# A change to a kernel

A Trainium2 kernel in Tile. Each change is traced through the code before it is run; then its result is given, and at the end why.

## The inputs

From the reference program:

~~~python
D_MODEL = 1024
BATCH = 1
SEQ = 256
DEPTH = 2
GRID_W = 64
CTX_LEN = 256
CHUNK = 128
EPS = 1e-6
ROPE_THETA = 10000.0
N_MOD = 9
A_WIDTH = D_MODEL // 2
A_GROUPS = 8
A_GROUP_DIM = A_WIDTH // A_GROUPS
ATT_HEADS = 8
ATT_KV_HEADS = 2
ATT_GROUP = ATT_HEADS // ATT_KV_HEADS
ATT_HEAD_DIM = (D_MODEL // 2) // ATT_HEADS
ATT_Q = ATT_HEADS * ATT_HEAD_DIM
ATT_KV = ATT_KV_HEADS * ATT_HEAD_DIM
EVEN_IN = 2 * A_WIDTH + ATT_Q + 2 * ATT_KV
EVEN_CAT = A_WIDTH + ATT_Q
ML_HEADS = 8
ML_QK_DIM = (D_MODEL // 2) // ML_HEADS
ML_V_DIM = D_MODEL // ML_HEADS
ML_QK = ML_HEADS * ML_QK_DIM
ML_V = ML_HEADS * ML_V_DIM
CONV_WIDTH = 3
ODD_IN = 2 * ML_QK + 2 * ML_V + 4 * ML_HEADS
FFN_HIDDEN = ((8 * D_MODEL // 3 + 127) // 128) * 128
N_EVEN = (DEPTH + 1) // 2
N_ODD = DEPTH // 2
kernel_name = "hybrid_gmlp_gqa_mlstm_dit_trunk"
_drawn_inputs = setup_inputs
def setup_inputs(seed: int = 0) -> dict:
    key = jax.random.key(seed)
    ks = jax.random.split(key, 24)
    def nrm(k, shape, scale=1.0):
        return jax.random.normal(k, shape, jnp.float32) * scale
    d, f = D_MODEL, FFN_HIDDEN
    gi = nrm(ks[18], (N_ODD, 2, ML_HEADS), 0.1)
    gf = jnp.linspace(3.0, 6.0, ML_HEADS, dtype=jnp.float32) + nrm(ks[19], (N_ODD, 2, ML_HEADS), 0.1)
    ml_gate_b = jnp.stack([gi[:, 0], gf[:, 0], gi[:, 1], gf[:, 1]], axis=1).reshape(N_ODD, 4 * ML_HEADS)
    return {
        "x": nrm(ks[0], (BATCH, SEQ, d)),
        "c": nrm(ks[1], (BATCH, d)),
        "ctx": nrm(ks[2], (BATCH, CTX_LEN, d)),
        "c_ctx": nrm(ks[3], (d,)),
        "mod_w": nrm(ks[4], (DEPTH, d, N_MOD * d), 0.5 * d ** -0.5),
        "mod_b": nrm(ks[5], (DEPTH, N_MOD * d), 0.1),
        "norm_g": 1.0 + nrm(ks[6], (DEPTH, 3, d), 0.1),
        "ffn_w13": nrm(ks[7], (DEPTH, 2, d, 2 * f), d ** -0.5),
        "ffn_w2": nrm(ks[8], (DEPTH, 2, f, d), f ** -0.5),
        "ab_w_in": nrm(ks[9], (N_EVEN, d, EVEN_IN), d ** -0.5),
        "ab_gate_norm_g": 1.0 + nrm(ks[10], (N_EVEN, A_WIDTH), 0.1),
        "ab_spatial_w": nrm(ks[11], (N_EVEN, A_GROUPS, CHUNK, CHUNK), CHUNK ** -0.5),
        "ab_spatial_b": 1.0 + nrm(ks[12], (N_EVEN, A_GROUPS, CHUNK), 0.1),
        "ab_q_norm_g": 1.0 + nrm(ks[13], (N_EVEN, ATT_HEAD_DIM), 0.1),
        "ab_k_norm_g": 1.0 + nrm(ks[14], (N_EVEN, ATT_HEAD_DIM), 0.1),
        "ab_w_out": nrm(ks[15], (N_EVEN, EVEN_CAT, d), EVEN_CAT ** -0.5),
        "ml_w_in": nrm(ks[16], (N_ODD, d, ODD_IN), d ** -0.5),
        "ml_conv_w": nrm(ks[17], (N_ODD, CONV_WIDTH, 2 * ML_QK), CONV_WIDTH ** -0.5),
        "ml_gate_b": ml_gate_b,
        "ml_out_norm_g": 1.0 + nrm(ks[20], (N_ODD, ML_V), 0.1),
        "ml_w_out": nrm(ks[21], (N_ODD, ML_V, d), ML_V ** -0.5),
        "final_norm_g": 1.0 + nrm(ks[22], (d,), 0.1),
    }
def setup_inputs(seed=0):
    import zlib
    import numpy as np
    out = dict(_drawn_inputs(seed))
    spreads = {}
    factors = {'ab_gate_norm_g': 3.298,
     'ab_spatial_b': 3.44,
     'ab_q_norm_g': 8.0,
     'ab_k_norm_g': 8.0,
     'ml_out_norm_g': 3.347}
    for name, (base, spread) in spreads.items():
        noise = np.random.default_rng([zlib.crc32(name.encode()), seed]).standard_normal(out[name].shape)
        drawn = base * np.exp(spread * noise) if base else spread * noise
        out[name] = jnp.asarray(drawn.astype(out[name].dtype))
    for name, factor in factors.items():
        out[name] = (out[name] * factor).astype(out[name].dtype)
    return out
~~~

## The kernel

This version passes the check below. Parts that the changes do not touch are left out, as marked.

~~~python
from contextlib import ExitStack, nullcontext
import concourse.bass as bass
import concourse.tile as tile
from concourse import mybir
from concourse.masks import make_identity
from concourse._compat import with_exitstack
F32 = mybir.dt.float32
F32R = mybir.dt.float32r
AF = mybir.ActivationFunctionType
ALU = mybir.AluOpType
AX = mybir.AxisListType
PSUM = bass.MemoryType.PSUM
P = 128
D = 1024
KD = D // P
T = 512
HT = 256
FH = 2816
KF = FH // P
EPS = 1e-6
# ... lines 21 to 26 stand in the diff
ONDVE = (((0, 6), (0, 7), (0, 8)), ((1, 0), (1, 1), (1, 2)), ((1, 6), (1, 7), (1, 8)))
STEPS = (
    ("D", "D", "D", "DV", "DVV", "VV", "VV", "V", "VVV", "VV", "VV", "VV", "V"),
    ("V", "V", "V", "VV", "V", "VD", "V", "VD", "VD"),
)
LATROUND = (1, 10)
MIXDIRECT = {1: (10, 11), 4: (12, 13), 7: (14, 15)}
ODDDIRECT = (10, 14, 18)
SOFF = 2
# ... lines 36 to 73 left out
):
# ... lines 75 to 79 left out
    const = ctx.enter_context(tc.tile_pool(name="const", bufs=1))
    zp = ctx.enter_context(tc.tile_pool(name="zp", bufs=1))
    rawp = ctx.enter_context(tc.tile_pool(name="rawp", bufs=4))
# ... lines 83 to 90 left out
    def wraw(src, k0, nk, c0, ncol, p=None):
        raw = (p or rawp).tile([P, 2048], F32, tag="raw", name="raw", bufs=7 if p else 4)
        v = raw[:, : nk * ncol].rearrange("p (k c) -> p k c", c=ncol)
        nc.sync.dma_start(
            out=v,
# ... lines 96 to 105 stand in the diff
    def mm3(ps, ah, al, bh, bl, start, stop):
        pe.matmul(ps, ah, bh, start=start, stop=False)
        pe.matmul(ps, ah, bl, start=False, stop=False)
        pe.matmul(ps, al, bh, start=False, stop=stop)
    def tr(out_ps, in_sb, n=P):
        pe.transpose(out_ps, in_sb, ident[:n, :n])
    def rstd_of(dst, src, scale):
        n = dst.shape[-1]
        dve.tensor_scalar(dst, src, scale, EPS, op0=ALU.mult, op1=ALU.add)
        pool.tensor_tensor(dst, dst, mhalf[: dst.shape[0], :n], op=ALU.pow)
    ident = const.tile([P, P], F32, name="ident")
    make_identity(nc, ident)
# ... lines 118 to 125 left out
    xin = xstack.enter_context(tc.tile_pool(name="xin", bufs=4))
# ... lines 127 to 132 left out
    def load_mod(k):
        raw = xin.tile([P, KD, 2, P], F32, tag="raw", name="mod0", bufs=7)
        for v in range(2):
            nc.sync.dma_start(
                out=raw[:, :, v],
                in_=mod_w[0][:, v * D + k * P : v * D + (k + 1) * P].rearrange("(k p) c -> p k c", p=P),
            )
        return raw
# ... lines 141 to 151 left out
    for l in range(2):
        br = xin.tile([72, P], F32, tag="brows", name="brows", bufs=2)
        nc.sync.dma_start(out=br, in_=mod_b[l].rearrange("(r p) -> r p", p=P))
        brs.append(br)
# ... lines 156 to 159 left out
    def token_tile(t):
        xt = xts[t]
        sq = xin.tile([P, D], F32, tag="raw", name="sq", bufs=7)
# ... lines 163 to 173 left out
        ps = abank("c_ps")
# ... lines 175 to 180 left out
    convw = cols[:, 56:80].rearrange("p (j r) -> p j r", j=3)
# ... lines 182 to 184 left out
        ps = abank("cols_ps")
# ... lines 186 to 191 left out
    def mod_round(k, raw):
        ps = abank("mod_ps")
        for i in range(4):
            for j in range(4):
                kh, v = j // 2, j % 2
                pe.matmul(
                    ps[32 * j : 32 * (j + 1), :P],
                    s_flat[:, 4 * (kh * 4 + i) + SOFF : 4 * (kh * 4 + i) + SOFF + 32],
                    raw[:, kh * 4 + i, v, :],
# ... lines 201 to 205 left out
    def mod_out(k, ps):
# ... lines 207 to 212 left out
        bb = modb[:, 0, k : 2 * KD : KD].unsqueeze(2).to_broadcast([P, 2, 2])
        dve.tensor_tensor(part, pv[:, 0], bb, op=ALU.add)
        dve.tensor_tensor(modT[0][:, k : 2 * KD : KD, :], pv[:, 1], part, op=ALU.add)
    group = {}
    hidp = [None]
    mraw, macc = [None], [None]
    def mod_load(l, r, kh):
        if mraw[0] is None:
            with tc.high_priority(offset=RAWLEAD):
                return wraw(mod_w[l], 4 * kh, 4, r * 512, 512)
        raw = mraw[0]().rearrange("p (k c) -> p k c", c=512)
        nc.sync.dma_start(
            out=raw,
            in_=mod_w[l][512 * kh : 512 * (kh + 1), r * 512 : (r + 1) * 512].rearrange("(k p) c -> p k c", p=P),
        )
        return raw
    def mod_round_dve(l, r):
        nv = 1 if (l, r) >= LATROUND else 2
        r0, n = next((a, b - a) for a, b in GROUPS[l] if a <= r < b)
        m = r - r0
        acc = macc[0](m, nv)
        for kh in range(2):
            raw = mod_load(l, r, kh)
            for k in range(4):
                for v in range(nv):
                    s1 = s_st[:, 4 * kh + k, SOFF + v : SOFF + v + 1]
                    if kh == 0 and k == 0:
                        dve.tensor_scalar(acc[v], raw[:, k], s1, None, op0=ALU.mult)
                    else:
                        dve.scalar_tensor_tensor(acc[v], raw[:, k], s1, acc[v], op0=ALU.mult, op1=ALU.add)
# ... lines 243 to 246 left out
        ps = group["ps"]
        with tc.high_priority(offset=GROUPED) if mraw[0] is None else nullcontext():
# ... lines 249 to 277 left out
    def mod_direct(l, rounds, halves=1):
        n = len(rounds)
        ps = abank("mdir_ps")
        for m, r in enumerate(rounds):
            for kh in range(2):
                raw = mod_load(l, r, kh)
                for j in range(4):
                    c0 = 4 * (4 * kh + j) + SOFF - 2 * m
# ... lines 286 to 322 left out
    def stats_from(acc, half):
        part, last = acc["sum"], acc["last"][half]
        st = abank("st_ps")
        for t in range(2):
            c0 = half * HT + t * P
# ... lines 328 to 341 left out
    def spread(rs):
        bc = abank("bc_ps")
        for t in range(2):
            dg = tmp.tile([P, P], F32, tag="diag", name="diag")
            dve.tensor_scalar(dg, ident, rs[:, t : t + 1], None, op0=ALU.mult)
            pe.matmul(bc[:, t * P : (t + 1) * P], ones, dg, start=True, stop=True)
        return bc
    def norm_z(l, i, half, bc, A, ks, z):
        B = mvec(l, 3 * i)
        sl = slice(half * HT, (half + 1) * HT)
        for k in ks:
# ... lines 353 to 357 left out
            if half == 1 and zctx[0] is not None:
                act.activation(zctx[0][:, k], t, AF.Identity, bias=B[:, k, half : half + 1])
            dve.scalar_tensor_tensor(
# ... lines 361 to 364 left out
                op0=ALU.add,
# ... lines 366 to 368 left out
    def norm_A(A, l, i, ks):
        n = ks.stop - ks.start
        nv = 1 if (l, 2 * (3 * i + 1)) >= LATROUND else 2
        dve.scalar_tensor_tensor(
            A[:, ks, :nv],
            mvec(l, 3 * i + 1)[:, ks, :nv],
            1.0,
            ng[:, l, i, ks].unsqueeze(2).to_broadcast([P, n, nv]),
            op0=ALU.add,
            op1=ALU.mult,
        )
    def new_A(l, i):
        A = tmp.tile([P, KD, 2], F32, tag="normA", name="normA")
        norm_A(A, l, i, slice(0, KD))
        return A
    def resid(acc, d, ps, c0, n, gate):
        for half in range(2):
            a, b = max(c0, half * HT), min(c0 + n, (half + 1) * HT)
            if a >= b:
                continue
            dve.scalar_tensor_tensor(
                hT[:, d, a:b],
                ps[:, a - c0 : b - c0],
# ... lines 392 to 394 left out
                op1=ALU.add,
            )
        if acc is None:
            return
        part = acc["sum"]
        if d == 0:
            act.activation(part[:, c0 : c0 + n], hT[:, d, c0 : c0 + n], AF.Square)
        elif d < KD - 1:
            sq = tmp.tile([P, T], F32, tag="sil", name="sq", bufs=NSIL)
            act.activation(sq[:, :n], hT[:, d, c0 : c0 + n], AF.Square)
            dve.tensor_tensor(part[:, c0 : c0 + n], part[:, c0 : c0 + n], sq[:, :n], op=ALU.add)
        else:
            sq = tmp.tile([P, HT], F32, tag="sil", name="sqlast", bufs=NSIL)
            act.activation(sq[:, :n], hT[:, d, c0 : c0 + n], AF.Square)
            acc["last"][c0 // HT] = sq
    def new_acc():
        return {"sum": tmp.tile([P, T], F32, tag="acc", name="acc", bufs=1), "last": {}}
    class Next:
# ... lines 413 to 415 left out
        def prep(self):
            if self.z is None:
                self.z = new_z(T if self.halves == 2 else T + 2)
                self.A = new_A(self.l, self.i)
        def feature(self, d):
            if self.halves == 2:
                return
            if self.z is None:
                self.prep()
                B = mvec(self.l, 3 * self.i)[:, :, 0:1].to_broadcast([P, KD, 2])
# ... lines 426 to 433 left out
        def half(self, acc, half):
# ... lines 435 to 440 left out
            def scale():
# ... lines 442 to 446 left out
            pend.extend([stats, scale])
    class Final:
# ... lines 449 to 451 left out
        def feature(self, d):
            if self.hg is None:
# ... lines 454 to 462 left out
        def finish(self, acc):
            rs = rstd(stats_from(acc, 0))
            self.turn(1)
            for hf in range(2):
                for t in range(2):
                    o = self.ot[:, hf * 2 + t, :512]
                    if t == 0:
                        act.activation(o, self.ps[hf, t], AF.Copy, scale=rs[:, t : t + 1])
                    else:
                        dve.tensor_scalar(o, self.ps[hf, t], rs[:, t : t + 1], None, op0=ALU.mult)
                    nc.sync.dma_start(out=out[0, t * P : (t + 1) * P, hf * 512 : (hf + 1) * 512], in_=o)
    def ffn(l, i, z, N, parts, nxt, first=None, raw=None, final=None):
        acc = new_acc()
        work = (s for r in (16, 17) for s in mod_round_dve(l, r))
# ... lines 477 to 483 stand in the diff
                sil = tmp.tile([P, T], F32, tag="sil", name="sil", bufs=NSIL)
                act.activation(sil[:, :N], pg[:, :N], AF.Silu)
                dve.tensor_tensor(sil[:, :N], sil[:, :N], pu[:, :N], op=ALU.mult)
                act.copy(hh[:, f], sil[:, :N])
                dve.tensor_tensor(hl[:, f], sil[:, :N], hh[:, f].bitcast(F32), op=ALU.subtract)
            def hidden_raw(f, pg, pu):
                col = hp.tile([P, 2], F32, tag="col", name="col", bufs=2)
                gu = hp.tile([P, 2, HT], F32, tag="gu", name="gu", bufs=2)
                for n, ps in enumerate((pg, pu)):
                    dve.tensor_copy(col[:, n : n + 1], ps[:, HT : HT + 1])
                    dve.tensor_tensor(gu[:, n], ps[:, :HT], raw.bc, op=ALU.mult)
                sil = tmp.tile([P, T], F32, tag="sil", name="sil", bufs=NSIL)
                act.activation(sil[:, :HT], gu[:, 0], AF.Silu, bias=col[:, 0:1])
                dve.scalar_tensor_tensor(sil[:, :HT], gu[:, 1], col[:, 1:2], sil[:, :HT], op0=ALU.add, op1=ALU.mult)
                act.copy(hh[:, f], sil[:, :HT])
                dve.tensor_tensor(hl[:, f], sil[:, :HT], hh[:, f].bitcast(F32), op=ALU.subtract)
            for cc in range(KF // 2):
                if cc == 0 and first is not None:
# ... lines 502 to 504 left out
                if cc == 1 and first is not None:
# ... lines 506 to 510 left out
                if cc == 0:
                    ws = [wsplit(r[:, :, j * P : (j + 1) * P], KD, P) for j in range(2) for r in (rg, ru)]
                    pss = [bank() for _ in range(4)]
                    if raw is not None:
# ... lines 515 to 517 left out
                        for n, (a, k) in enumerate(order):
                            if n in RAWPOKES:
                                poke()
                            mm3(
                                pss[a][:, : HT + 2], ws[a][0][:, k], ws[a][1][:, k],
# ... lines 523 to 527 left out
                    for n, (c0, c1) in enumerate(parts):
# ... lines 529 to 533 left out
                        for a, k in order:
                            if a == 0 and k in POKES:
                                poke()
                            mm3(
                                pss[a][:, c0:c1], ws[a][0][:, k], ws[a][1][:, k],
                                z[0][:, k, c0:c1], z[1][:, k, c0:c1], k == 0, k == KD - 1,
# ... lines 540 to 542 left out
                else:
                    for j in range(2):
                        if cc == 1 and j == 0 and first is not None:
                            continue
                        pss = []
                        for r in (rg, ru):
                            wh, wl = wsplit(r[:, :, j * P : (j + 1) * P], KD, P)
                            ps = abank("ps") if raw is not None and cc == 1 else bank()
                            for k in range(KD):
                                mm3(ps[:, :N], wh[:, k], wl[:, k], z[0][:, k, :N], z[1][:, k, :N], k == 0, k == KD - 1)
                            pss.append(ps)
# ... lines 554 to 558 left out
            for dp in range(KD // 2):
                last = dp == KD // 2 - 1
                for half, (c0, c1) in enumerate([(0, HT), (HT, T)] if last and N == T else [(0, N)]):
                    pss = [bank() for _ in range(2)]
                    for k0, nk in ((0, 8), (8, 7), (15, 7)):
                        if final is not None and last and k0 == 15:
                            final.turn(0)
                        r = wraw(w2[l, i], k0, nk, dp * 256, 256)
                        for j in range(2):
                            wh, wl = wsplit(r[:, :, j * P : (j + 1) * P], nk, P)
                            for k in range(nk):
# ... lines 570 to 572 left out
                                mm3(
                                    pss[j][:, c0:c1], wh[:, k], wl[:, k],
                                    hh[:, kk, c0:c1], hl[:, kk, c0:c1], kk == 0, kk == KF - 1,
                                )
                    for j in range(2):
                        resid(acc, dp * 2 + j, pss[j][:, c0:c1], c0, c1 - c0, gate)
                        if final is not None:
                            final.feature(dp * 2 + j)
                    if last and nxt is not None:
                        nxt.half(acc, half)
            if final is not None:
                final.finish(acc)
    def ffn512(l, i, z, nxt, direct, ondve, first=None):
        acc = new_acc()
        W = w13[l, i]
# ... lines 588 to 596 left out
        with tc.tile_pool(name=f"hid{l}{i}", bufs=1) as hp:
            hidp[0] = hp
            mraw[0] = lambda: hp.tile([P, 2048], F32, tag="q", name="mraw", bufs=2)
            def acc_tiles(m, nv):
                if m % 2:
                    return [tmp.tile([P, T], F32, tag="sil", name="mod_acc", bufs=NSIL) for _ in range(nv)]
                return [hp.tile([P, T], F32, tag="sl", name="mod_acc", bufs=2) for _ in range(nv)]
            macc[0] = acc_tiles
            nh = max(b - a for a, b in CHUNKS)
            hh = hp.tile([P, nh, T], F32R, name="hh")
            hl = hp.tile([P, nh, T], F32R, name="hl")
            lat, ctx = slice(0, HT), slice(HT, T)
            lo4, hi4 = slice(0, 4), slice(4, 8)
            B = {"B11": (lo4, lat), "B21": (hi4, lat), "B22": (hi4, ctx), "T1": (lo4, ctx)}
            mov = {n: (z[0][:, ks, ts], z[1][:, ks, ts]) for n, (ks, ts) in B.items()}
            for n in ("T2", "T3", "T4"):
                mov[n] = tuple(hp.tile([P, 4, HT], F32R, name=f"{n}{p}") for p in "hl")
# ... lines 614 to 621 left out
                zf[name] = rawp.tile([P, KD, HT], F32, tag="raw", name=name, bufs=4)
# ... lines 623 to 641 left out
            def src(cc, u, kh):
                c0 = (1 - u) * FH + cc * 256
# ... lines 644 to 646 left out
            class Pair:
# ... lines 648 to 650 left out
                    r = rawp.tile([P, 2048], F32, tag="raw", name="rsum", bufs=4)
# ... lines 652 to 654 left out
                    r = rawp.tile([P, 2048], F32, tag="raw", name="rpl", bufs=4)
# ... lines 656 to 659 left out
                def split(self, n):
                    raw = self.raw
# ... lines 662 to 689 left out
            def sil_tile(name):
                return hp.tile([P, T], F32, tag="sl", name=name, bufs=2)
# ... lines 692 to 778 left out
            else:
                rg, ru = load_cc(0)
                ws = [wsplit(r[:, :, j * P : (j + 1) * P], KD, P) for j in range(2) for r in (rg, ru)]
# ... lines 782 to 786 left out
                for n, ts in enumerate((lat, ctx)):
# ... lines 788 to 795 left out
                    for a, k in order:
                        if a == 0 and k in POKES:
                            poke()
                        mm3(pss[a][:, ts], ws[a][0][:, k], ws[a][1][:, k], z[0][:, k, ts], z[1][:, k, ts], k == 0, k == KD - 1)
# ... lines 800 to 806 left out
            for ch, (f0, f1) in enumerate(CHUNKS):
                open_pair(pr)
                while cc * 2 < f1:
                    nx = Pair(cc + 1) if (cc + 1) * 2 < f1 else None
                    pair_products(pr, nx, cc * 2 - f0, ahead.pop())
                    ahead.append(False)
# ... lines 813 to 818 left out
                for dp in range(KD // 2):
                    if dp == 3 and ch == 0:
                        pr = Pair(cc)
                    last = ch == len(CHUNKS) - 1 and dp == KD // 2 - 1
                    def load_block(k0, n):
                        if not spare:
                            t = rawp.tile([P, 2048], F32, tag="raw", name="raw2", bufs=4)
                            spare.extend([half_tile(t, 1), half_tile(t, 0)])
                        v = spare.pop()[:, :n]
                        nc.sync.dma_start(
                            out=v,
                            in_=w2[l, i][(f0 + k0) * P : (f0 + k0 + n) * P, dp * 256 : (dp + 1) * 256].rearrange(
# ... lines 831 to 833 left out
                        return wsplit(v, n, 256)
                    pss = [bank() for _ in range(2)]
                    kept = {}
                    for half, ts in enumerate((lat, ctx) if last else (slice(0, T),)):
                        for k0, n in blocks:
# ... lines 839 to 841 left out
                            for j in range(2):
                                cs = slice(j * P, (j + 1) * P)
# ... lines 844 to 856 left out
                        def finish(dp=dp, pss=pss, ts=ts, ch=ch):
                            for j in range(2):
                                resid(acc if ch else None, dp * 2 + j, pss[j][:, ts], ts.start, ts.stop - ts.start, gate)
                        if ch == 0 and dp == 0:
                            late.append(finish)
# ... lines 862 to 870 left out
    def fm_weights(src, c0):
        r = wraw(src, 0, KD, c0, 256)
        return [wsplit(r[:, :, j * P : (j + 1) * P], KD, P) for j in range(2)]
    def fm_body(ws, z, N, consume, between=None):
        for j in range(2):
            wh, wl = ws[j]
            ps = bank()
            for k in range(KD):
                mm3(ps[:, :N], wh[:, k], wl[:, k], z[0][:, k, :N], z[1][:, k, :N], k == 0, k == KD - 1)
                if k == 3 and N == T:
                    yield
                if k == 3 and between is not None:
                    between()
            consume(j, ps[:, :N])
            yield
    def tm_weights(src, c0):
        r = wraw(src, 0, KD, c0, 256)
        return [wsplit(r[:, 4 * s : 4 * s + 4, :], 4, 256) for s in range(2)]
    def tm_tile(ws, t, z, consume, between=None):
        ps = bank()
        o = ps[:, :256]
        sl = slice(t * P, (t + 1) * P)
        for k in range(KD):
            wh, wl = ws[k // 4]
            if between is not None and k == 4:
# ... lines 896 to 901 left out
    def tm_body(ws, z, consume):
        for t in range(4):
            tm_tile(ws, t, z, consume)
            yield
    def stream(chunks):
        ws = chunks[0][0]()
        for n, (_, body) in enumerate(chunks):
            here = ws
            if n + 1 < len(chunks):
                ws = chunks[n + 1][0]()
            yield from body(here)
    def out_proj(load, korder, zh, zl, N, gate, nxt):
        acc = new_acc()
        for q in range(2):
# ... lines 916 to 922 stand in the diff
                def step(a, k):
                    if a not in pss:
                        pss[a] = (bank if a < 2 or N < T or ko == 0 else abank)()[:, : c1 - c0]
                    mm3(
                        pss[a], ws[a][0][:, k], ws[a][1][:, k],
                        zh[:, k, c0:c1], zl[:, k, c0:c1], k == korder[0], k == korder[-1],
                    )
                early = [(a, k) for k in korder[:ko] for a in range(4)]
                if N == T:
# ... lines 932 to 936 left out
                for a in range(4):
# ... lines 938 to 941 left out
                    resid(acc, q * 4 + a, pss[a], c0, c1 - c0, gate)
# ... lines 943 to 947 left out
    def even_mixer(l, z, em, nxt):
        W = ab_w_in[0]
# ... lines 950 to 966 left out
        lo64, hi64 = slice(0, 64), slice(64, 128)
# ... lines 968 to 972 left out
        def ssq_rstd(ps, nh, dst, scale):
# ... lines 974 to 976 left out
            dve.tensor_reduce(dst, sq[:, :n].rearrange("p (h d) -> p h d", d=HD), axis=AX.X, op=ALU.add)
            k = 1.0 / (scale * scale)
            dve.tensor_scalar(dst, dst, k / HD, k * EPS, op0=ALU.mult, op1=ALU.add)
            pool.tensor_tensor(dst, dst, mhalf[:, :nh], op=ALU.pow)
        def rope_g(t, ps, nh, which, dst):
            n = nh * HD
            p3 = ps.rearrange("p (h d) -> p h d", d=HD)
            if t >= 2:
                dve.tensor_tensor(dst, p3, gb[:, which].unsqueeze(1).to_broadcast([P, nh, HD]), op=ALU.mult)
# ... lines 986 to 990 left out
            dve.tensor_tensor(dst, p3, tabC[:, t, which].unsqueeze(1).to_broadcast([P, nh, HD]), op=ALU.mult)
            for h in range(2):
                dve.tensor_tensor(
                    sv[:, :, h].rearrange("p (n x) e -> p n x e", x=2),
                    qv[:, :, 1 - h].rearrange("p (n x) e -> p n x e", x=2),
                    tv[:, :, h].unsqueeze(1).to_broadcast([P, nh, 2, 16]),
                    op=ALU.mult,
                )
            pool.tensor_tensor(dst, dst, s3[:, :n].rearrange("p (h d) -> p h d", d=HD), op=ALU.add)
# ... lines 1000 to 1004 left out
        def q_transpose(t):
# ... lines 1006 to 1009 left out
            p3 = pt.rearrange("p (j t) -> p j t", j=4)
            for w in range(2):
                own, other = (lo64, hi64) if w == 0 else (hi64, lo64)
                act.copy(qst[t][own, :, w], p3[own])
                dve.tensor_tensor(qst[t][other, :, w], p3[own], qst[t][own, :, w].bitcast(F32), op=ALU.subtract)
        def k_transpose(t):
# ... lines 1016 to 1018 left out
            sl = slice(t * P, (t + 1) * P)
            p3 = pt[:, : 2 * P].rearrange("p (w t) -> p w t", w=2)
            act.copy(kst[:, :, 0, sl], p3)
            dve.tensor_tensor(kst[:, :, 1, sl], p3, kst[:, :, 0, sl].bitcast(F32), op=ALU.subtract)
        def use_kv(t, ps):
# ... lines 1024 to 1030 left out
            dve.tensor_tensor(
                ks.rearrange("p (h w d) -> p h w d", h=2, w=2),
                k3.unsqueeze(2).to_broadcast([P, 2, 2, HD]),
                rs[:, :2].unsqueeze(2).unsqueeze(3).to_broadcast([P, 2, 2, HD]),
# ... lines 1035 to 1038 left out
        wq = [tm_weights(W, 1024 + 256 * w) for w in range(2)]
# ... lines 1040 to 1043 left out
        for w in range(2):
# ... lines 1045 to 1048 left out
            if w == 0:
                wkv = tm_weights(W, 1536)
        wv0 = tm_weights(W, 512)
# ... lines 1052 to 1098 left out
        def gate_pair(i):
# ... lines 1100 to 1111 left out
            dve.scalar_tensor_tensor(
# ... lines 1113 to 1115 left out
                bbc[:, i].unsqueeze(1).to_broadcast([P, 4, P]),
                op0=ALU.mult,
                op1=ALU.add,
# ... lines 1119 to 1122 left out
        def v_part(cv):
            return (lambda: tm_weights(W, 512 + cv * 256)) if cv else (lambda: wv0), lambda ws: tm_body(ws, z, use_v(cv))
        def u_part(cv):
# ... lines 1126 to 1129 left out
            return (lambda: fm_weights(W, cv * 256)), lambda ws: fm_body(ws, z, T, use_u)
        def gmlp():
            return stream([v_part(0), u_part(0), v_part(1), u_part(1)])
# ... lines 1133 to 1136 left out
        def att_score(n):
# ... lines 1138 to 1141 left out
            for w in range(2):
# ... lines 1143 to 1151 left out
                scs.append(sc)
# ... lines 1153 to 1155 left out
            for w in range(2):
# ... lines 1157 to 1160 left out
                act.activation(
                    pr[:, :nk], scs[w][:, :nk], AF.Exp, bias=mx[:, w : w + 1], scale=rq, accum_out=sm[:, w : w + 1]
                )
                prs.append(pr)
# ... lines 1165 to 1179 left out
        def att_value(n):
# ... lines 1181 to 1194 left out
            if p == 3:
                pv3 = pv.rearrange("p (i t) -> p i t", i=4)
                sl = slice(t * P, (t + 1) * P)
# ... lines 1198 to 1207 left out
        def wout(dp):
            raw = rawp.tile([P, 2048], F32, tag="raw", name="raw")
            v = raw.rearrange("p (k c) -> p k c", c=256)
            cs = slice(dp * 256, (dp + 1) * 256)
# ... lines 1212 to 1220 left out
        for n in range(16):
            if n in MIXDIRECT:
                rounds = mod_direct(0, MIXDIRECT[n])
            if rounds is not None:
# ... lines 1225 to 1227 left out
            if next(g, "end") == "end":
                if og_ is None:
# ... lines 1230 to 1237 left out
    def odd_mixer(l, z, om, nxt):
        W = ml_w_in[0]
        hidp[0] = om
        mraw[0] = None
        macc[0] = lambda m, nv: [om.tile([P, 512], F32, tag="mod_acc", name="mod_acc", bufs=1)]
        work = (s for r in range(12, 16) for s in mod_round_dve(l, r))
        direct = mod_direct(l, (10, 11))
# ... lines 1245 to 1259 stand in the diff
        for cq in range(2):
            for _ in fm_body(wq[cq], z, HT, lambda j, ps: conv_silu(cq * 2 + j, ps, HT, qT[:, cq * 2 + j]), poke):
                pass
        settle()
        G0 = 3072
        gw = rawp.tile([P, 2048], F32, tag="raw", name="gw")
# ... lines 1266 to 1269 left out
        for gi, r0 in ((0, 0), (2, 32), (1, 64), (3, 96)):
            nc.sync.dma_start(
                out=gwv[:, :, r0 : r0 + 8],
                in_=W[:, G0 + 8 * gi : G0 + 8 * gi + 8].rearrange("(k p) c -> p k c", p=P),
            )
            nc.sync.dma_start(
                out=gbias[r0 : r0 + 8, :], in_=gate_b[0, 8 * gi : 8 * gi + 8].rearrange("(g o) -> g o", o=1)
            )
        wh, wl = wsplit(gwv, KD, P)
        gps = bank("gate_ps")
        for k in range(KD):
# ... lines 1281 to 1298 stand in the diff
        act.activation(ab[fr], ab[fr], AF.Exp, scale=-1.0)
        uu = om.tile([P, T], F32, tag="gt", name="uu", bufs=7)
        dve.tensor_scalar(uu[fr], ab[fr], 1.0, None, op0=ALU.add)
        ln = om.tile([P, T], F32, tag="gt", name="ln", bufs=7)
        act.activation(ln[fr], uu[fr], AF.Ln)
# ... lines 1304 to 1321 left out
        for n in range(4):
            s = slice(n * P, (n + 1) * P)
            dve.tensor_tensor_scan(out=bcum[:, s], data0=LF[:, s], data1=LF[:, s], initial=0.0, op0=ALU.add, op1=ALU.bypass)
# ... lines 1325 to 1329 left out
        for n in range(4):
            s = slice(n * P, (n + 1) * P)
# ... lines 1332 to 1334 left out
            if n < 3:
                e = (n + 1) * P - 1
                dve.tensor_tensor(mst[:, n + 1 : n + 2], bcum[:, e : e + 1], M[:, e : e + 1], op=ALU.add)
# ... lines 1338 to 1342 left out
        for n in range(4):
            e = (n + 1) * P - 1
            s = slice(n * P, (n + 1) * P)
            act.activation(ep[:, s], cc[:, s], AF.Exp, bias=NM[:, e : e + 1])
            if n in (1, 2):
                act.activation(aN[:, n - 1 : n], mst[:, n : n + 1], AF.Exp, bias=NM[:, e : e + 1])
            if n >= 2:
                act.activation(aj[:, (n - 2) * P : (n - 1) * P], NM[:, s], AF.Exp, bias=mst[:, n : n + 1])
# ... lines 1351 to 1356 stand in the diff
        reorder(pk, cc, 0, 0)
        reorder(pk, cc, 32, 32)
        pkl = om.tile([64, 3, HT], F32, name="pkl")
        for i, (src, off) in enumerate(((fl, 0), (NM, HT), (aj, 0))):
# ... lines 1361 to 1365 left out
        def sel(d, p):
            return selp[:, d, 2 * p : 2 * p + 2, :].rearrange("r h c -> r (h c)")
# ... lines 1368 to 1373 left out
        def columns():
# ... lines 1375 to 1384 left out
                    i = P + 8 + 2 * (d * 4 + p)
                    pe.matmul(pt[:, i : i + 2], sel(d, p)[0:64].bitcast(F32), aN, start=True, stop=True)
            act.copy(tokf, pt[:, :P].rearrange("p (t r) -> p t r", t=2))
            dve.tensor_copy(ogT, pt[:, P : P + 8])
# ... lines 1389 to 1395 stand in the diff
        def v_part(p):
            def body(ws):
                vs[p] = om.tile([P, 4, 2, VW], F32, tag="v", name="v", bufs=2)
                pool.memset(vs[p][:, :, :, ML_V:VW], 1.0)
                return tm_body(
                    ws, z, lambda t, ps: act.copy(vs[p][:, t, :, 0:ML_V], ps.rearrange("p (h e) -> p h e", e=ML_V))
                )
            return (lambda: tm_weights(W, 1024 + p * 256)), body
        def o_part(p):
            def body(ws):
                sgs[p] = om.tile([P, 2, HT], F32, tag="sg", name="sg", bufs=4)
                def use_o(j, ps):
                    act.activation(sgs[p][:, j], ps, AF.Sigmoid)
                    dve.tensor_scalar(sgs[p][:, j], sgs[p][:, j], ogT[:, 2 * p + j : 2 * p + j + 1], None, op0=ALU.mult)
                return fm_body(ws, z, HT, use_o)
            return (lambda: fm_weights(W, 2048 + p * 256)), body
        def kvo():
            return stream([k_part(0), k_part(1), v_part(0)] + [o_part(p) for p in range(4)] + [v_part(p) for p in range(1, 4)])
        seq = ((2, 3, 0), (3, 2, 1))
        Cs, qas = {}, {}
        def states(p):
            pt = abank("kt_ps")
            for t in range(4):
                tr(pt[:, t * P : (t + 1) * P], kT[:, p, t * P : (t + 1) * P])
            ek = om.tile([P, 6, P], F32, tag="ek", name="ek", bufs=2)
            for n in range(3):
                for d in range(2):
                    t = seq[d][n]
                    c0 = 64 + 32 * d + 2 * p
                    dve.tensor_tensor(
                        ek[:, 2 * n + d].rearrange("p (h e) -> p h e", e=64),
                        pt[:, t * P : (t + 1) * P].rearrange("p (h e) -> p h e", e=64),
                        tokc[:, t, c0 : c0 + 2].unsqueeze(2).to_broadcast([P, 2, 64]),
# ... lines 1429 to 1431 left out
            for n in range(3):
# ... lines 1433 to 1445 left out
                else:
                    for d in range(2):
                        dve.scalar_tensor_tensor(
                            C[:, d, n - 1], C[:, d, 2 - n], adec[:, d * 4 + p, n - 1 : n], ps3[:, d], op0=ALU.mult, op1=ALU.add
# ... lines 1450 to 1455 left out
            dve.scalar_tensor_tensor(
                qas[p],
                qT[:, p].unsqueeze(1).to_broadcast([P, 2, HT]),
# ... lines 1459 to 1466 left out
        def weights(h):
            p, w = h // 2, h % 2
            hp = slice(64 * w, 64 * w + 64)
            nmb = abank("nmb_ps")
            for d in range(2):
                pe.matmul(
                    nmb[:, d * HT : (d + 1) * HT],
                    selh[:, 32 * d + h : 32 * d + h + 1].to_broadcast([P, P]),
# ... lines 1475 to 1479 left out
            for t in range(2):
                ts = slice(t * P, (t + 1) * P)
                pe.matmul(st[:, ts], kT[hp, p, ts], qT[hp, p, ts], start=True, stop=True)
            wt = om.tile([P, 512], F32, tag="gt", name="wt", bufs=7)
            for d in range(2):
                for t in range(2):
                    o = d * HT + t * P
                    dve.tensor_scalar(
                        wt[:, o : o + P], nmb[:, o : o + P], tokc[:, t, 32 * d + h : 32 * d + h + 1], 0.0, op0=ALU.add, op1=ALU.min
# ... lines 1489 to 1491 left out
            pool.tensor_tensor(w4, w4, mask.unsqueeze(2).to_broadcast([P, 2, 2, P]), op=ALU.mult)
            w3 = wt.rearrange("p (d j) -> p d j", d=2)
            dve.tensor_tensor(w3, w3, st[:, :HT].unsqueeze(1).to_broadcast([P, 2, HT]), op=ALU.mult)
            wts[h] = wt
        def combine(h):
            p, w = h // 2, h % 2
            hp = slice(64 * w, 64 * w + 64)
            hs = om.tile([P, 2, ML_V], F32, tag="hs", name="hs", bufs=3)
            ss = om.tile([P, 2], F32, tag="ss", name="ss", bufs=3)
            for t in range(2):
                nd = abank("nd_ps")
                nd3 = nd[:, : 2 * VW].rearrange("p (d e) -> p d e", e=VW)
                for d in range(2):
# ... lines 1505 to 1508 left out
                    pe.matmul(
                        nd3[:, d, :], qas[p][hp, d, t * P : (t + 1) * P], Cs[p][hp, d, idx, :], start=False, stop=True
# ... lines 1511 to 1516 left out
                act.activation(hs[:, t], nd3[:, 0, 0:ML_V], AF.Copy, scale=dn[:, 0:1])
                dve.scalar_tensor_tensor(hs[:, t], nd3[:, 1, 0:ML_V], dn[:, 1:2], hs[:, t], op0=ALU.mult, op1=ALU.add)
# ... lines 1519 to 1534 left out
        def run(n):
            for _ in range(n):
                next(g, None)
                ran[0] += 1
                if ran[0] in FILLODD:
                    with tc.high_priority(offset=LEAD):
                        next(work, None)
                if ran[0] in ODDDIRECT:
# ... lines 1543 to 1550 stand in the diff
        og_ = out_proj(lambda dp: wraw(ml_w_out[0], 0, KD, dp * 256, 256), list(range(KD)), rh, rl, HT, mvec(l, 5), nxt)
        for h in range(8):
            if h < 7 and h % 2 == 0:
                weights(h + 1)
            run(1)
            if h < 6:
                run(1)
# ... lines 1558 to 1586 left out
    wraws = [rawp.tile([P, 2048], F32, tag="raw", name="raw0", bufs=4).rearrange("p (k c) -> p k c", c=256) for _ in wcol]
    first = [bank() for _ in range(4)] + [abank() for _ in range(2)]
    wsp = []
    for a in range(6):
        wp, nb = (whp, NWH) if a < 4 else (xin, 2)
        wsp.append(
# ... lines 1593 to 1604 left out
    def mod_part(k):
        if k not in mods:
            mods[k] = load_mod(k)
        if k % 2 == 0:
            ks = slice(k, k + 2)
            for i in range(4):
                load_w(i, ks, slice(0, P if i >= 2 else 256))
        mod_out(k, sums[k] if k in sums else mod_round(k, mods[k]))
        norm_A(A, 0, 0, slice(k, k + 1))
# ... lines 1614 to 1628 left out
    for i in (2, 3):
        load_w(i, slice(0, KD), slice(P, 256))
# ... lines 1631 to 1637 left out
    with tc.tile_pool(name="em", bufs=1) as em:
# ... lines 1639 to 1647 left out
    with tc.tile_pool(name="om", bufs=1) as om:
        odd_mixer(1, z, om, nxt)
    ffn(1, 1, nxt.z, HT, [(0, HT)], None, raw=nxt, final=Final())
# ... lines 1651 to 1668 left out
def kernel(**inputs):
# ... lines 1670 to 1678 left out
    for name, a in vals.items():
        arrays[f"in_{name}_dram"] = a
        args.append(nc.dram_tensor(f"in_{name}_dram", a.shape, _mybir.dt.from_np(a.dtype), kind="ExternalInput").ap())
    for i, (shape, dtype) in enumerate(_OUTS):
        dt = _mybir.dt.from_np(_np.dtype(dtype))
        args.append(nc.dram_tensor(f"out_{i}_dram", shape, dt, kind="ExternalOutput").ap())
# ... lines 1685 to 1688 left out
~~~

## The check

Each version is built for the chip and then run in the instruction-level simulator with its race detector on. The run must end, and the outputs must be finite and agree with the reference within bounds. A version can fail by a data race, a semaphore race, a deadlock, NaN or inf, wrong values, a read of memory that it has not written, or a refusal by the build. The simulator fills memory that was never written with NaN and refuses most reads of bytes that still belong to an earlier tile. Tile gives a tile its slot at its first write; tiles of one tag take their slots in the order in which the code first writes them, while other ready work may be reordered; a deadlock over slots is found when the kernel is built. The race detector takes semaphore waits and drains, with what follows from them, as order. Queue order serves between TensorE's matmuls and transposes, except in the row-tile case below; on another engine it does not order a compute instruction's write after an earlier compute instruction's read, whatever the distance. It also counts as data races, when nothing orders them, two engines on one PSUM bank and 32-partition quadrant, reads included; two matmuls from different row tiles of one tiling mode into one bank and quadrant; and two Pool instructions in which different Q7 cores both read or both write the same 16 partitions, the cores being counted from each operand's start partition. A wait on an engine's compute instruction covers its earlier compute instructions. Most reads of SBUF or PSUM bytes last written under another tensor's name are refused, padding included.

## Change 1, to the kernel above

~~~diff
--- before.py
+++ after.py
@@ -21,6 +21,7 @@
 HD = 64
 LEAD = 60
 RAWLEAD = 160
+CONVLEAD = 300
 GROUPED = 400
 GROUPS = (((6, 9),), ((0, 3), (6, 9), (12, 16), (16, 18)))
 DIRECT = (((0, (4, 5)), (0, (9,))), ((0, (16, 17)), (1, (3,))), ((1, (4, 5)), (1, (9,))))
@@ -96,10 +97,14 @@
             in_=src[k0 * P : (k0 + nk) * P, c0 : c0 + ncol].rearrange("(k p) c -> p k c", p=P),
         )
         return v
-    def wsplit(view, a, b):
+    def wsplit(view, a, b, into=None):
+        if into is not None:
+            return split_into(view, *into)
         hi_t, lo_t = (whp.tile([P, 1024], F32R, tag=tg, name=tg) for tg in ("whi", "wlo"))
         hi = hi_t[:, : a * b].rearrange("p (a b) -> p a b", b=b)
         lo = lo_t[:, : a * b].rearrange("p (a b) -> p a b", b=b)
+        return split_into(view, hi, lo)
+    def split_into(view, hi, lo):
         act.copy(hi, view)
         dve.tensor_tensor(lo, view, hi.bitcast(F32), op=ALU.subtract)
         return hi, lo
@@ -477,7 +482,7 @@
         with tc.tile_pool(name=f"hid{l}{i}", bufs=1) as hp:
             hidp[0] = hp
             mraw[0] = lambda: hp.tile([P, 2048], F32, tag="mraw", name="mraw", bufs=1)
-            macc[0] = lambda m, nv: [hp.tile([P, T], F32, tag="mod_acc", name="mod_acc", bufs=2)]
+            macc[0] = lambda m, nv: [hp.tile([P, T], F32, tag="gu", name="mod_acc", bufs=2)]
             hh = hp.tile([P, KF, N], F32R, name="hh")
             hl = hp.tile([P, KF, N], F32R, name="hl")
             def hidden(f, pg, pu):
@@ -916,7 +921,12 @@
             ws = []
             for dp in range(2):
                 r = load(2 * q + dp)
-                ws += [wsplit(r[:, :, j * P : (j + 1) * P], KD, P) for j in range(2)]
+                for j in range(2):
+                    into = None
+                    if N < T and q == 1 and dp == 0 and j == 0:
+                        t = rawp.tile([P, 2, KD, P], F32R, tag="raw", name="wq1", bufs=4)
+                        into = (t[:, 0], t[:, 1])
+                    ws.append(wsplit(r[:, :, j * P : (j + 1) * P], KD, P, into))
             for half, (c0, c1) in enumerate([(0, HT), (HT, T)] if N == T else [(0, N)]):
                 pss = {}
                 ko = 6 if q == 0 and half == 0 else 0
@@ -1245,15 +1255,17 @@
         VW = ML_V + 2
         def conv_silu(j, ps, N, dst):
             y = om.tile([P, T], F32, tag="gt", name="cy", bufs=7)
-            act.activation(y[:, :N], ps, AF.Copy, scale=convw[:, 1, j : j + 1])
+            with tc.high_priority(offset=CONVLEAD):
+                act.activation(y[:, :N], ps, AF.Copy, scale=convw[:, 1, j : j + 1])
             y3 = y[:, :N].rearrange("p (s t) -> p s t", t=HT)
             p3 = ps.rearrange("p (s t) -> p s t", t=HT)
-            dve.scalar_tensor_tensor(
-                y3[:, :, 1:HT], p3[:, :, 0 : HT - 1], convw[:, 0, j : j + 1], y3[:, :, 1:HT], op0=ALU.mult, op1=ALU.add
-            )
-            dve.scalar_tensor_tensor(
-                y3[:, :, 0 : HT - 1], p3[:, :, 1:HT], convw[:, 2, j : j + 1], y3[:, :, 0 : HT - 1], op0=ALU.mult, op1=ALU.add
-            )
+            with tc.high_priority(offset=CONVLEAD):
+                dve.scalar_tensor_tensor(
+                    y3[:, :, 1:HT], p3[:, :, 0 : HT - 1], convw[:, 0, j : j + 1], y3[:, :, 1:HT], op0=ALU.mult, op1=ALU.add
+                )
+                dve.scalar_tensor_tensor(
+                    y3[:, :, 0 : HT - 1], p3[:, :, 1:HT], convw[:, 2, j : j + 1], y3[:, :, 0 : HT - 1], op0=ALU.mult, op1=ALU.add
+                )
             act.activation(dst, y[:, :N], AF.Silu)
         qT = om.tile([P, 4, HT], F32, name="qT")
         wq = [fm_weights(W, cq * 256) for cq in range(2)]
@@ -1281,18 +1293,7 @@
             mm3(gps, wh[:, k], wl[:, k], z[0][:, k], z[1][:, k], k == 0, k == KD - 1)
         G = om.tile([P, T], F32, tag="gt", name="G", bufs=7)
         act.activation(G, gps, AF.Identity, bias=gbias)
-        selp = om.tile([P, 2, 8, 64], F32R, name="selp")
-        selh = om.tile([P, 64], F32R, name="selh")
-        for q in range(2):
-            qr = slice(64 * q, 64 * q + 64)
-            dve.tensor_copy(selh[qr], ident[qr, qr])
-            for d in range(2):
-                c0 = 64 * q + 32 * d
-                dve.tensor_copy(selp[qr, d], ident[qr, c0 : c0 + 8].unsqueeze(2).to_broadcast([64, 8, 64]))
-        mask = om.tile([P, 2, P], F32, name="mask")
-        pool.memset(mask, 0.125)
-        pool.affine_select(mask[:, 0], mask[:, 0], pattern=[[1, P]], compare_op=ALU.is_ge, fill=0.0, base=0, channel_multiplier=-1)
-        pool.affine_select(mask[:, 1], mask[:, 1], pattern=[[-1, P]], compare_op=ALU.is_ge, fill=0.0, base=0, channel_multiplier=1)
+        wk0 = fm_weights(W, 512)
         fr = slice(64, 128)
         ab = om.tile([P, T], F32, tag="gt", name="ab", bufs=7)
         dve.scalar_tensor_tensor(ab[fr], G[fr], -1.0, G[fr], op0=ALU.mult, op1=ALU.max)
@@ -1351,6 +1352,18 @@
         fl = om.tile([64, HT], F32, name="fl")
         dve.tensor_tensor(fl, NM[:, HT:T], bcum[:, HT:T], op=ALU.subtract)
         act.activation(fl, fl, AF.Exp)
+        selp = om.tile([P, 2, 8, 64], F32R, name="selp")
+        selh = om.tile([P, 64], F32R, name="selh")
+        for q in range(2):
+            qr = slice(64 * q, 64 * q + 64)
+            dve.tensor_copy(selh[qr], ident[qr, qr])
+            for d in range(2):
+                c0 = 64 * q + 32 * d
+                dve.tensor_copy(selp[qr, d], ident[qr, c0 : c0 + 8].unsqueeze(2).to_broadcast([64, 8, 64]))
+        mask = om.tile([P, 2, P], F32, name="mask")
+        pool.memset(mask, 0.125)
+        pool.affine_select(mask[:, 0], mask[:, 0], pattern=[[1, P]], compare_op=ALU.is_ge, fill=0.0, base=0, channel_multiplier=-1)
+        pool.affine_select(mask[:, 1], mask[:, 1], pattern=[[-1, P]], compare_op=ALU.is_ge, fill=0.0, base=0, channel_multiplier=1)
         pk = om.tile([P, T], F32, tag="gt", name="pk", bufs=7)
         reorder(pk, ep, 64, 0)
         reorder(pk, ep, 96, 32)
@@ -1389,7 +1402,7 @@
             dve.tensor_copy(adec, pt[:, P + 8 : P + 24].rearrange("p (i n) -> p i n", n=2))
         kT = om.tile([P, 4, T], F32, name="kT")
         def k_part(ck):
-            return (lambda: fm_weights(W, 512 + ck * 256)), lambda ws: fm_body(
+            return (lambda: fm_weights(W, 512 + ck * 256) if ck else wk0), lambda ws: fm_body(
                 ws, z, T, lambda j, ps: conv_silu(4 + ck * 2 + j, ps, T, kT[:, ck * 2 + j])
             )
         vs, sgs = {}, {}
@@ -1543,8 +1556,8 @@
                     next(direct, None)
         run(8)
         run(4)
+        run(4)
         columns()
-        run(4)
         states(0)
         weights(0)
         run(4)
~~~

### Trace

1. Hunks in order.
 - A constant `CONVLEAD = 300`.
 - `wsplit` gains `into`; `split_into` holds the old copy and subtract.
 - `ffn`: `macc` moves from tag `mod_acc` to tag `gu`, bufs 2.
 - `out_proj`: for N<T, q=1, first block, the split goes to a `raw` tile `wq1`, `[P, 2, KD, P]` F32R.
 - `conv_silu`: three instructions get a priority offset.
 - Odd mixer: `selp`, `selh` and `mask` move from after `G` to after `fl`.
 - `wk0 = fm_weights(W, 512)` is issued early, and `k_part(0)` returns it.
 - The third run, `run(4)`, moves in front of `columns()`.

2. `split_into` operands. `act.copy(hi, view)` and `dve.tensor_tensor(lo, view, hi.bitcast(F32), ...)` are the old two lines. With `into=None` the tiles are still `whi` and `wlo`, sliced to `a * b`. Calls without the fourth argument generate the same work.

3. `wq1`. Does `t` fit its tag, and is all of it written before it is read? Per partition it is 2·8·128·4 = 8192 bytes, equal to `[P, 2048]` F32. `r[:, :, 0:128]` is `[P, 8, 128]`, the shape of `t[:, 0]` and of `t[:, 1]`. ScalarE writes the first half and VectorE the second, both in SBUF, so all 8192 bytes carry the new name before `mm3` reads `ws[0][0][:, k]`. Both halves are F32R, as the other weights are.

4. Slots of `raw` around `wq1`. Can the four slots lock? In q=1 the first writes run r(2), `wq1`, r(3). r(2) ends after its two splits, r(3) after its two, and `wq1` after the a=0 products. Those products need r(3) only through the splits of dp=1, so at most three of these tiles are live together. A fourth slot remains for a later load, and `wq1` never waits for something that itself needs `wq1` first. The printed lines show no cycle.

5. `macc` on `gu`. `gu` is `[P, 2, HT]`, 2048 bytes; `mod_acc` is `[P, T]`, 2048 bytes. Rounds 16 and 17 are at or after `LATROUND = (1, 10)`, so nv is 1 and the one-element list is long enough. The tile starts with `dve.tensor_scalar(acc[v], raw[:, k], s1, ...)`, a full write at kh=0, k=0, before any accumulate. Could an accumulator and `gu` starve each other? With one accumulator held, `gu` rotates through the other slot, each released by the `activation` and `scalar_tensor_tensor` of its own f, which stand earlier than the next f. The accumulator's last readers stand at lines 249 to 277, which are left out, so its release cannot be followed to the end. No printed line makes a reader of an accumulator depend on a later `gu`.

6. `conv_silu` priority. The activation writes y, the two `scalar_tensor_tensor` read and update y and read `ps`, and the Silu reads y. Program order is unchanged, and Tile derives its waits from these accesses. The ScalarE and VectorE reads of one PSUM bank stay chained through y.

7. `wk0`. Are its four weight tiles still held when used? They are written after the gate weights' split and consumed by `fm_body` from the first `next(g)` on. Apart from k_part(1)'s load in `stream`, the printed code has no `wsplit` between. `stream` calls `chunks[0][0]()`, which returns `wk0`, then loads k_part(1), the same order of weight tiles as before. ck=0 gives column 512 in both forms.

8. `selp`, `selh`, `mask`. Printed readers are `sel` (in `columns`), `weights` with `selh` and the `mask` multiply. All stand after the new place. Lines 1304 to 1321 and 1325 to 1342 are unseen; nothing printed there names these tiles. The Pool instructions keep their order among themselves.

9. `run(4)` before `columns()`. Which generator steps now precede `columns()`? The order is `run(8)`, `run(4)`, `run(4)`, `columns()`, so 16 steps; before it was 12. The stream is `[k_part(0), k_part(1), v_part(0)] + [o_part(p) for p in range(4)] + ...`.
 - k_part(0) has N = T, so `fm_body` yields at `k == 3 and N == T` and again after `consume`: 2 per j, 4 in all, steps 1 to 4.
 - k_part(1): steps 5 to 8.
 - v_part(0): `tm_body` yields for t = 0 to 3, steps 9 to 12.
 - o_part(0) has N = HT, no middle yield, one per j: steps 13 and 14.
 - o_part(1): steps 15 and 16.

10. What steps 13 to 16 read. `use_o` is called before its yield. It issues `act.activation(sgs[p][:, j], ps, AF.Sigmoid)` and then `dve.tensor_scalar(sgs[p][:, j], sgs[p][:, j], ogT[:, 2 * p + j : 2 * p + j + 1], ...)`. At step 13 this reads ogT column 0, at 14 column 1, at 15 column 2, at 16 column 3.

11. Who writes `ogT`? The printed writer is inside `columns`: `dve.tensor_copy(ogT, pt[:, P : P + 8])`. In the old order this ran between steps 12 and 13, exactly ahead of the first read. Now it is traced after step 16. Could Tile's dependency tracking move it ahead? Dependencies follow traced order: four reads precede the write, so the write is ordered after those reads, not before them. The tile also has no slot until its first write. Could step 13 be later than counted? `run` calls `next(g, None)` once per trip, and the count of 12 agrees exactly with the old place of `columns()`. The line that creates `g` is left out, but the alignment and the list in `kvo` support it.

12. The other products of `columns`, `tokc`, `tokf` and `adec`, are read by `states`, `weights` and `combine`, still called after `columns()`. They stay sound; only `ogT` is exposed.

13. Weighing. Steps 3 to 8 show no fault in the printed lines; step 5 keeps a small open part. Step 11 is independent of schedule: the output gate's per-partition scalar is read from a tile whose first write comes later in the trace. The forecast is a read of memory that was never written, met at `use_o` of `o_part(0)`, with NaN in the output gate as what would follow if the read were let through.

Verdict before the run: it reads memory that it has not written, or goes out of bounds (chance of passing: 4 in 100).

### Result

The version read memory that it had not written, or went out of bounds.

~~~text
RuntimeError: Attempt to read data for sbuf tensor ogT_13777 (id: 1419) accessed memory that's potentially conflicting with
  - hl_9877 (line 612, id: 1032)
~~~

## Trying a fix

Steps 10 and 11 found it: `ogT_13777` (id 1419) is the gate column tile that `use_o` reads before `columns` writes it, and `hl_9877` (id 1032, line 612) is `ffn512`'s older tile on those bytes. The repair must put `columns()` before step 13, so the third `run(4)` returns behind it.

~~~diff
--- before.py
+++ after.py
@@ -1557,6 +1557,6 @@
         run(8)
         run(4)
+        columns()
         run(4)
-        columns()
         states(0)
         weights(0)
~~~

Twelve steps end with `v_part(0)`, so the copy into `ogT` is again traced before `o_part(0)` reads column 0, and the wait follows from that write. The early `wk0`, the moved selectors, `wq1` and the shared `gu` slots stay. The stopped run had passed the build, but the code behind `use_o`, with `wq1` and the last `ffn`, has not been simulated to its end. Reordering could also shift slots, yet this order is the original one, so a pass is likely. Chance of passing: 86 in 100.

The patched version passed the check.

The run confirms that `columns()` ahead of step 13 supplies `ogT`; the patched version was not run on a chip. The patch cures the fault and gives up only the early third `run(4)`, so `o_part(0)` and `o_part(1)` follow `columns()` again. "The repair must put `columns()` before step 13" is too strong: only the write of `ogT` has to precede its reads. No hunk was tested alone. The count of twelve steps also assumes that the left-out lines that make `g` take no step from it.

## Why change 1 failed

The deciding rule is in the task's check: most reads of bytes that still belong to an earlier tile are refused, as this one of `ogT` was. A write traced after the reads cannot supply them.

A chip would be harmed too (not run): by the code's order, four blocks `sgs[p][:, j]` of the output gate would be scaled with leftover data.

The trace in hindsight. The forecast was right. Steps 9 to 11 decided it: 16 steps recount correctly, and the reads of columns 0 to 3 precede the only printed writer.

One side remark in step 13 is off: "with NaN in the output gate as what would follow". The message places the bytes in the memory of `hl`, so leftover bytes of a feed-forward tile would be read, not necessarily NaN.

Step 12 rests on unseen lines: it calls `tokc` a product of `columns`, but the printed part shows only `tokf`, `ogT` and `adec` written there. No printed line of `states` or `weights` reads `tokf`, either.

Step 4 says that the a=0 products need r(3) through the splits of dp=1. By the printed `step`, they read only `ws[0]`, which is `wq1`, so they do not need r(3) at all; its conclusion is not weakened by this. Step 8 calls lines 1325 to 1342 unseen, though 1330, 1331 and 1335 to 1337 are printed; they name none of the moved tiles.

The open doubt of step 5, the unseen readers of the accumulator in `gu`, is settled by the build, where a deadlock over slots is found: change 1 passed it, and so did the patched version, which keeps that line. The early `wk0`, the moved `selp`, `selh` and `mask`, and `wq1` stand in it as well.

To carry over. When a call that writes a tile moves past steps of a generator, count the yields of each stage up to the new place and check that none of the stages now run earlier reads what the call writes.
